# A change to a kernel

A Trainium2 kernel in raw Bass for eight cores. Each change is traced through the code before it is run; then its result is given, and at the end why.

## The inputs

From the reference program:

~~~python
D_MODEL = 1024
BATCH = 2
SEQ = 8192
DEPTH = 2
EPS = 1e-6
NEG_INF = -1e30
CHUNK = 128
A_GROUPS = 4
A_WIDTH = D_MODEL
A_GROUP_DIM = A_WIDTH // A_GROUPS
B_WIDTH = D_MODEL
POOL_WINDOWS = (2, 4, 8, 16)
B_GROUPS = len(POOL_WINDOWS)
B_GROUP_DIM = B_WIDTH // B_GROUPS
MIX0_IN = 3 * A_WIDTH + 2 * B_WIDTH
MIX0_OUT = A_WIDTH + B_WIDTH
N_HEADS = 16
N_KV_HEADS = 4
HEAD_DIM = 64
GQA_GROUP = N_HEADS // N_KV_HEADS
C_WIDTH = N_HEADS * HEAD_DIM
KV_WIDTH = N_KV_HEADS * HEAD_DIM
MIX1_IN = 2 * C_WIDTH + 2 * KV_WIDTH
WINDOW = 128
ATTN_BLOCK = 128
ROPE_THETA = 500000.0
ROT_DIM = HEAD_DIM // 4
kernel_name = "hybrid_gmlp_pool_swa_encoder"
def setup_inputs(seed: int = 0) -> dict:
    key = jax.random.key(seed)
    ks = jax.random.split(key, 16)
    f32 = jnp.float32
    nrm = lambda k, shp, sc: jax.random.normal(k, shp, f32) * sc
    return {
        "x": nrm(ks[0], (BATCH, SEQ, D_MODEL), 1.0),
        "norm_0": 1.0 + nrm(ks[1], (D_MODEL,), 0.05),
        "w_in_0": nrm(ks[2], (D_MODEL, MIX0_IN), D_MODEL ** -0.5),
        "a_v_norm_0": 1.0 + nrm(ks[3], (A_WIDTH,), 0.05),
        "a_spatial_w_0": nrm(ks[4], (A_GROUPS, CHUNK, CHUNK), CHUNK ** -0.5),
        "a_spatial_b_0": 1.0 + nrm(ks[5], (A_GROUPS, CHUNK), 0.1),
        "b_group_w_0": nrm(ks[6], (B_GROUPS, B_GROUP_DIM, B_GROUP_DIM), B_GROUP_DIM ** -0.5),
        "b_scale_0": 1.0 + nrm(ks[7], (B_WIDTH,), 0.05),
        "w_out_0": nrm(ks[8], (MIX0_OUT, D_MODEL), MIX0_OUT ** -0.5),
        "norm_1": 1.0 + nrm(ks[9], (D_MODEL,), 0.05),
        "w_in_1": nrm(ks[10], (D_MODEL, MIX1_IN), D_MODEL ** -0.5),
        "sink_1": nrm(ks[11], (N_HEADS,), 0.5),
        "w_out_1": nrm(ks[12], (C_WIDTH, D_MODEL), C_WIDTH ** -0.5),
        "final_norm": 1.0 + nrm(ks[13], (D_MODEL,), 0.05),
    }
~~~

## The kernel

This version passes the check below. Parts that the changes do not touch are left out, as marked.

~~~python
import numpy as np
import concourse.bass as bass
import concourse.mybir as mybir
from concourse.bass_utils import run_bass_kernel_spmd
from concourse.alu_op_type import AluOpType as ALU
AF = mybir.ActivationFunctionType
F32 = mybir.dt.float32
BF16 = mybir.dt.bfloat16
SBUF_LO = 16512
SBUF_HI = 229344
D = 1024
S_LEN = 8192
NTK = 2304
NTILE = 18
EPS = 1e-6
N_CORES = 8
POOLW = (2, 4, 8, 16)
class Sched:
    def __init__(self, nc):
        self.nc = nc
        self.names = ['pe', 'act', 'dve', 'pool', 'sp']
        self.prog = {e: [] for e in self.names}
        self.cnt = {e: 0 for e in self.names}
        self.sems = {}
        self.known = {e: {} for e in self.names}
        self.lastw = {}
        self.readers = {}
        self.dcount = {}
        self.dkeys = {}
        self.nwaits = 0
    def sem(self, sk):
        if sk not in self.sems:
            self.sems[sk] = self.nc.alloc_semaphore(name=sk.replace(':', '_'))
        return self.sems[sk]
    def _waits(self, eng, reads, writes):
        deps = {}
        def add(sk, v, raw):
            if sk == 'E:' + eng and eng == 'pe':
                return
            if deps.get(sk, 0) < v:
                deps[sk] = v
# ... lines 42 to 60 left out
        return waits
    def _record(self, me, reads, writes):
        for k in reads:
            self.readers.setdefault(k, {})[me[0]] = me[1]
        for k in writes:
            self.lastw[k] = me
            self.readers[k] = {}
    def op(self, eng, fn, reads=(), writes=(), signal=True):
        waits = self._waits(eng, reads, writes)
        sk = 'E:' + eng
        self.sem(sk)
        if signal:
            self.cnt[eng] += 1
            me = (sk, self.cnt[eng])
        else:
            me = (sk, self.cnt[eng] + 1)
        self.prog[eng].append((waits, fn, me if signal else None))
        self._record(me, reads, writes)
    def dma(self, queue, out, in_, reads=(), writes=(), sem=None):
        waits = self._waits(queue, reads, writes)
        sk = 'D:' + sem
        self.sem(sk)
        self.dcount[sk] = self.dcount.get(sk, 0) + 16
        me = (sk, self.dcount[sk])
        self.prog[queue].append((waits, lambda e: e.dma_start(out=out, in_=in_), me))
        self._record(me, reads, writes)
        ks = self.dkeys.setdefault(sk, set())
        ks.update(writes)
        for k in ks:
            if k in self.lastw and self.lastw[k][0] == sk:
                self.lastw[k] = me
    def dma_t(self, out, in_, reads, writes, sem):
        waits = self._waits('sp', reads, writes)
        sk = 'D:' + sem
        self.sem(sk)
        self.dcount[sk] = self.dcount.get(sk, 0) + 16
        me = (sk, self.dcount[sk])
        self.prog['sp'].append((waits, lambda e: e.dma_start_transpose(out=out, in_=in_), me))
        self._record(me, reads, writes)
    def alias(self, new, old):
        m = {}
        for k in old:
            if k in self.lastw:
                sk, v = self.lastw[k]
                m[sk] = max(m.get(sk, 0), v)
            for sk, v in self.readers.get(k, {}).items():
                m[sk] = max(m.get(sk, 0), v)
        for k in new:
            r = self.readers.setdefault(k, {})
            for sk, v in m.items():
                r[sk] = max(r.get(sk, 0), v)
    def wait_all(self, eng, keys):
        waits = self._waits(eng, keys, ())
        self.prog[eng].append((waits, None, None))
    def emit(self, block):
        deco = {'pe': block.tensor, 'act': block.scalar, 'dve': block.vector,
                'pool': block.gpsimd, 'sp': block.sync}
        for e in self.names:
            prog = self.prog[e]
            def body(eng, prog=prog):
                for waits, fn, me in prog:
                    for sk, v in waits:
                        eng.wait_ge(self.sems[sk], v)
                    if fn is not None:
                        inst = fn(eng)
                        if me is not None:
                            inst.then_inc(self.sems[me[0]], 16 if me[0][0] == 'D' else 1)
            deco[e](body)
    def mm(self, out, lhsT, rhs, start, stop, reads, writes, signal=None):
        if signal is None:
            signal = stop
        self.op('pe', lambda e: e.matmul(out, lhsT, rhs, start=start, stop=stop), reads, writes, signal)
    def act(self, out, in_, func, reads, writes, **kw):
        self.op('act', lambda e: e.activation(out=out, in_=in_, func=func, **kw), reads, writes)
    def copy(self, eng, out, in_, reads, writes):
        if eng == 'act':
            self.op('act', lambda e: e.activation(out=out, in_=in_, func=AF.Copy), reads, writes)
        else:
            self.op(eng, lambda e: e.tensor_copy(out=out, in_=in_), reads, writes)
    def tt(self, eng, out, in0, in1, op, reads, writes):
        self.op(eng, lambda e: e.tensor_tensor(out=out, in0=in0, in1=in1, op=op), reads, writes)
    def ts(self, eng, out, in0, s1, s2, op0, op1, reads, writes):
        if op1 is None:
            self.op(eng, lambda e: e.tensor_scalar(out=out, in0=in0, scalar1=s1, scalar2=None, op0=op0),
                    reads, writes)
        else:
            self.op(eng, lambda e: e.tensor_scalar(out=out, in0=in0, scalar1=s1, scalar2=s2, op0=op0, op1=op1),
                    reads, writes)
    def stt(self, out, in0, scalar, in1, op0, op1, reads, writes):
        self.op('dve', lambda e: e.scalar_tensor_tensor(out=out, in0=in0, scalar=scalar, in1=in1,
                                                        op0=op0, op1=op1), reads, writes)
class Region:
    def __init__(self, nc, base, size):
        self.nc, self.base, self.size, self.off = nc, base, size, 0
    def at(self, name, shape, dtype):
        esz = 4 if dtype == F32 else 2
        n = int(np.prod(shape[1:])) * esz
        n = (n + 63) // 64 * 64
        assert self.off + n <= self.size, f"{name}: {self.off + n - self.size} bytes over"
        t = self.nc.alloc_sbuf_tensor_at(name, list(shape), dtype, offset=self.base + self.off)
        self.off += n
        return t
def build():
    nc = bass.Bass("TRN2", target_bir_lowering=False)
    S = Sched(nc)
    def din(name, shape):
        return nc.dram_tensor(name, list(shape), F32, kind="ExternalInput").ap()
# ... lines 168 to 180 left out
    d_gf = din("gf_bc", [128, D])
    d_ident = din("ident", [128, 128])
    d_wsT = din("wsT", [128, 4, 128])
    d_bbc = din("b_bc", [128, 4, 128])
    d_gv = din("gv_col", [128, 8])
    d_bsc = din("bsc_col", [128, 8])
    d_edge = din("edge", [128, 4, 16])
    d_mk = din("masks", [128, 3, 2, 128])
    d_cos = din("cos", [128, NTILE, 16])
    d_sin = din("sin", [128, NTILE, 16])
    d_sink = din("sink_bc", [128, 16])
    out = nc.dram_tensor("out", [16 * 128, D], F32, kind="ExternalOutput").ap()
# ... lines 193 to 195 left out
    sizes[0] = ('C', SBUF_HI - SBUF_LO - total)
    base, at = {}, SBUF_LO
    for name, n in sizes:
        base[name] = (at, n)
        at += n
    def region(name, skip=0, size=None):
        b, n = base[name]
        return Region(nc, b + skip, (n if size is None else skip + size) - skip)
    C = region('C')
    IDF = C.at("IDF", [128, 128], F32)
    ONES = C.at("ONES", [128, 128], F32)
    MHALF = C.at("MHALF", [128, 4], F32)
    ST = C.at("ST", [128, 64], F32)
    R4 = [C.at(f"R4_{i}", [128, 4], F32) for i in range(2)]
    JUNK = C.at("JUNK", [128, D], BF16)
    G0C = C.at("G0C", [128, 8], F32)
    GV = C.at("GV", [128, 8], F32)
    BSC = C.at("BSC", [128, 8], F32)
    EDGE = C.at("EDGE", [128, 4, 16], F32)
    ESK = C.at("ESK", [128, 16], F32)
    DEN = C.at("DEN", [128, 16], F32)
    PS = nc.alloc_psum_tensor("ps", [128, 8, 512], F32)
    PB = [PS[:, i, :] for i in range(8)]
    rr = {'pb': 0, 'st': 0, 'n': 8}
    def next_pb():
        i = rr['pb'] % rr['n']
        rr['pb'] += 1
        return PB[i], f'pb{i}'
    def new_stat():
        i = rr['st']
        rr['st'] += 1
        assert i < 64
        return ST[:, i:i + 1], f'st{i}'
    def rstd_from_sumsq(st, stk):
        S.ts('pool', st, st, 1.0 / D, EPS, ALU.mult, ALU.add, [stk], [stk])
        S.tt('pool', st, st, MHALF[:, 0:1], ALU.pow, [stk, 'mhalf'], [stk])
    def norm_stats(x_ap, xkey):
        st, stk = new_stat()
        S.act(JUNK[:], x_ap, AF.Square, [xkey], ['junk', stk], accum_out=st)
        rstd_from_sumsq(st, stk)
        return st, stk
    GRP = [(0, 272, 256), (256, 512, 512), (768, 512, 512), (1280, 512, 512), (1792, 512, 512)]
    TIL = [(0, t * 128) if t < 2 else (1 + (t - 2) // 4, (t - 2) % 4 * 128) for t in range(NTILE)]
    rh = region('H')
    HT = [rh.at(f"HT{j}", [128, 8, n], BF16) for j, (_, n, _) in enumerate(GRP)]
    rv = region('V')
    XS = [rv.at(f"XS{i}", [128, 8, 512], F32) for i in range(2)]
    X0 = region('V').at("X0", [128, 8, 272], F32)
    VB = region('V').at("VB", [128, NTILE, D], BF16)
    rya = region('YA')
    XS.append(rya.at("XS2", [128, 8, 512], F32))
    SQ = [rya.at(f"SQ{i}", [128, 512], F32) for i in range(4)]
    SA = [rya.at(f"SA{i}", [128, 512], F32) for i in range(2)]
    SB = rya.at("SB", [128, 512], F32)
    DG = rya.at("DG", [128, 512], F32)
    rya = region('YA')
    XB = [rya.at(f"XB{i}", [128, 2320], F32) for i in range(2)]
    TA = rya.at("TA", [128, 2320], F32)
    TB = rya.at("TB", [128, 2320], F32)
    rya, ryb = region('YA'), region('YB')
    YA = [rya.at(f"YA{j}", [128, 8, n], BF16) for j, (_, _, n) in enumerate(GRP)]
    YB = [ryb.at(f"YB{j}", [128, 8, n], BF16) for j, (_, _, n) in enumerate(GRP)]
    rw = region('WA')
    WBG = [rw.at(f"WBG{c}", [128, 8, 128], BF16) for c in range(8)]
    rw = region('WA')
    WV = [rw.at(f"WV{n}", [128, 8, 512], BF16) for n in range(2)]
    WXT = region('WB').at("WXT", [128, 8, 1024], BF16)
    rw = region('WB')
    WUG = [rw.at(f"WUG{i}", [128, 2, 8, 128], BF16) for i in range(3)]
    M1 = [rw.at(f"M1_{i}", [128, 512], F32) for i in range(2)]
    WP = region('WC').at("WP", [128, 8, 1024], BF16)
    WG = region('WG').at("WG", [128, 4, 2, 256], BF16)
    TG = [None, None]
# ... lines 269 to 272 left out
    UC = [rg.at(f"UC{i}", [128, 512], F32) for i in range(2)]
    WO0 = [region('WA').at("WO0A", [128, 8, 1024], BF16), region('WC').at("WO0B", [128, 8, 1024], BF16)]
    WST = C.at("WST", [128, 4, 128], BF16)
    RAK = C.at("RAK", [128, 4, 16], F32)
    BBCat = C.base + C.off
    BBC = C.at("BBC", [128, 4, 128], F32)
    X1 = Region(nc, base['H'][0], base['H'][1] + base['V'][1]).at("X1", [128, NTILE, D], F32)
    def xs(j):
        return XS[j % 3] if j else X0
    def xkey(j, h):
        return f'xs{j % 3}_{h}' if j else f'x0_{h}'
    def load_x(j, after=None):
        if after:
            S.wait_all('sp', [after])
        for h in range(4):
            src = d_xa[j - 1, :, 2 * h:2 * h + 2, :] if j else d_xb[:, 2 * h:2 * h + 2, :]
            S.dma('sp', xs(j)[:, 2 * h:2 * h + 2, :], src, writes=[xkey(j, h)], sem=xkey(j, h))
    def load_wbg(c):
        S.dma('pool', WBG[c][:], d_wbg[c], writes=[f'wbg{c}'], sem=f'wbg{c}')
# ... lines 292 to 297 left out
    for i in range(2):
        S.op('dve', lambda e, i=i: e.memset(R4[i][:], 1.0), writes=[f'r4_{i}'])
    S.wait_all('pool', ['x0_1'])
    for c in range(4):
        load_wbg(c)
# ... lines 303 to 305 left out
        _, n, _ = GRP[j]
# ... lines 307 to 323 left out
    def blocks(n):
        return [(b, min(128, n - 128 * b)) for b in range((n + 127) // 128)]
    def n_col(j):
        _, n, _ = GRP[j]
        sa, sak = SA[j % 2], f'sa{j % 2}'
        r4, r4k = R4[j % 2], f'r4_{j % 2}'
        pc, pck = next_pb()
        for b, m in blocks(n):
            S.mm(pc[0:m, b:b + 1], sa[:, 128 * b:128 * b + m], ONES[:, 0:1], True, True, [sak, 'ones'], [pck],
                 signal=(128 * b + m == n))
        full = n // 128
        S.ts('dve', r4[:, 0:full], pc[:, 0:full], 1.0 / D, EPS, ALU.mult, ALU.add, [pck], [r4k])
        if n % 128:
            m = n % 128
            S.ts('dve', r4[0:m, full:full + 1], pc[0:m, full:full + 1], 1.0 / D, EPS, ALU.mult, ALU.add, [pck], [r4k])
        nb = len(blocks(n))
        S.tt('pool', r4[:, 0:nb], r4[:, 0:nb], MHALF[:, 0:nb], ALU.pow, [r4k, 'mhalf'], [r4k])
        full = n // 128
        S.tt('dve', DG[:, 0:full * 128].rearrange("p (b q) -> p b q", b=full),
             IDF[:].unsqueeze(1).broadcast_to([128, full, 128]),
             r4[:, 0:full].unsqueeze(2).broadcast_to([128, full, 128]), ALU.mult, ['idf', r4k], ['dg'])
        if n % 128:
            m = n % 128
            S.ts('dve', DG[:, full * 128:n], IDF[:, 0:m], r4[:, full:full + 1], None, ALU.mult, None,
                 ['idf', r4k], ['dg'])
    def n_bc(j):
        _, n, _ = GRP[j]
        pr, prk = next_pb()
        S.mm(pr[:, 0:n], ONES[:], DG[:, 0:n], True, True, ['ones', 'dg'], [prk])
        nrm_pr[j] = (pr, prk)
    def n_h(j, kc):
        off, n, _ = GRP[j]
        pr, prk = nrm_pr[j]
        S.stt(HT[j][:, kc, :], xs(j)[:, kc, :], G0C[:, kc:kc + 1], pr[:, 0:n], ALU.mult, ALU.mult,
              [xkey(j, kc // 2), 'g0', prk], [f'ht{j}_{kc}'])
    def gate(j, c):
        off, _, n = GRP[j]
        pg, pgk = next_pb()
        for kc in range(8):
            S.mm(pg[:, 0:n], WBG[c][:, kc, :], HT[j][:, kc, 0:n], kc == 0, kc == 7,
                 [f'ht{j}_{kc}', f'wbg{c}'], [pgk])
        return lambda: S.act(YB[j][:, c, :], pg[:, 0:n], AF.Silu, [pgk], [f'yb{j}_{c}'])
    def fold(m):
        for gp in range(2):
            pw, pwk = next_pb()
            for gi in range(2):
                g = 2 * gp + gi
                for h in range(2):
                    S.mm(pw[:, gi * 256:gi * 256 + 256], WXT[:, 2 * g + h, m * 128:(m + 1) * 128], WG[:, g, h, :],
                         h == 0, h == 1, [f'wxt{g}', 'wg'], [pwk], signal=(gi == 1 and h == 1))
            S.copy('act' if gp else 'dve', WP[:, m, gp * 512:gp * 512 + 512], pw[:, :], [pwk], [f'wp{m}_{gp}'])
    def load_wv(i):
        S.alias([f'wv{i}'], [f'wbg{2 * i}', f'wbg{2 * i + 1}'])
        n, h = i // 2, i % 2
        S.dma('pool', WV[n][:, 4 * h:4 * h + 4, :], d_wv[n, :, 4 * h:4 * h + 4, :], writes=[f'wv{i}'], sem=f'wv{i}')
    def hs(j, *kcs):
        return [lambda kc=kc: n_h(j, kc) for kc in kcs]
    def sqs(j, *kcs):
        return [lambda kc=kc: n_sq(j, kc) for kc in kcs]
    plan = {}
    def put(j, c, *fns):
        plan.setdefault((j, c), []).extend(fns)
    for c in range(4):
        put(0, c, *sqs(1, 2 * c, 2 * c + 1))
    put(0, 3, lambda: n_col(1))
    put(0, 5, lambda: n_bc(1), *hs(1, *range(8)))
    for c, kcs in enumerate(((0, 1, 2), (3, 4, 5), (6, 7))):
        put(1, c, *sqs(2, *kcs))
    put(1, 3, lambda: n_col(2))
    put(1, 5, lambda: n_bc(2), *hs(2, *range(8)))
    for j in (3, 4):
        for i, (a, b) in enumerate(((j - 2, 6), (j - 2, 7), (j - 1, 0), (j - 1, 1))):
            put(a, b, *sqs(j, 2 * i, 2 * i + 1))
        put(j - 1, 3, lambda j=j: n_col(j))
        put(j - 1, 5, lambda j=j: n_bc(j), *hs(j, *range(8)))
    for m in range(8):
        put(4, m, lambda m=m: fold(m))
    for m in range(4):
        put(4, 2 * m + 1, lambda m=m: load_wv(m))
    for kc in range(8):
        n_sq(0, kc)
    n_col(0)
    n_bc(0)
    for kc in range(8):
        n_h(0, kc)
    S.wait_all('pool', ['xs1_1'])
    for c in range(4, 8):
        load_wbg(c)
    load_x(2, 'wbg5')
    S.alias([f'xs0_{h}' for h in range(4)], [f'x0_{h}' for h in range(4)])
    load_x(3, 'xs2_1')
    for j in range(5):
        for c in range(8):
# ... lines 417 to 420 left out
            if (j, c) == (0, 7):
                load_x(4, 'xs0_1')
                S.dma('sp', BSC[:], d_bsc[:, :], writes=['bsc'], sem='c_bsc')
                S.dma('sp', EDGE[:], d_edge[:, :, :], writes=['edge'], sem='c_edge')
                S.dma('sp', BBC[:], d_bbc[:, :, :], writes=['bbc'], sem='c_bbc')
                S.dma('sp', GV[:], d_gv[:, :], writes=['gv'], sem='c_gv')
                S.dma('sp', ESK[:], d_sink[:, :], writes=['esk'], sem='c_esk')
            if (j, c) == (2, 3):
                S.wait_all('pool', ['xs1_1'])
                S.dma('pool', WG[:], d_wg[:, :, :, :], writes=['wg'], sem='c_wg')
                for h in range(4):
                    S.dma('pool', WXT[:, 2 * h:2 * h + 2, :], d_wxt[h], writes=[f'wxt{h}'], sem=f'wxt{h}')
                S.dma('pool', WST[:], d_wsT[:, :, :], writes=['wst'], sem='c_wst')
    for g, w in enumerate(POOLW):
        S.ts('dve', BSC[:, 2 * g:2 * g + 2], BSC[:, 2 * g:2 * g + 2], 1.0 / w, None, ALU.mult, None, ['bsc'], ['bsc'])
    def load_ug(c):
        S.dma('pool', WUG[c % 3][:], d_wug[c], writes=[f'wug{c % 3}'], sem=f'wug{c % 3}')
# ... lines 438 to 444 left out
        for j, (off, n, _) in enumerate(GRP):
# ... lines 446 to 455 left out
    def pooling(c, xi):
# ... lines 457 to 459 left out
        N = NTK + 16
# ... lines 461 to 477 left out
        for j, (off, _, n) in enumerate(GRP):
            S.stt(YB[j][:, c, :], dst[:, 8 + off:8 + off + n], BSC[:, c:c + 1], YB[j][:, c, :], ALU.mult, ALU.mult,
                  [dk, 'bsc', f'yb{j}_{c}'], [f'yb{j}_{c}'])
    def v_tile(t):
        j, off = TIL[t]
        for nb in range(2):
            pv, pvk = next_pb()
            for kc in range(8):
                S.mm(pv[:, :], HT[j][:, kc, off:off + 128], WV[nb][:, kc, :], kc == 0, kc == 7,
                     [f'ht{j}_{kc}', f'wv{2 * nb + kc // 4}'], [pvk])
            S.act(VB[:, t, nb * 512:(nb + 1) * 512], pv[:, :], AF.Gelu_apprx_tanh, [pvk], [f'vb{t}'])
        st, stk = norm_stats(VB[:, t, :], f'vb{t}')
        return lambda: S.act(VB[:, t, :], VB[:, t, :], AF.Copy, [f'vb{t}', stk], [f'vb{t}'], scale=st)
# ... lines 491 to 503 left out
        for _ in range(quota[i]):
# ... lines 505 to 513 left out
    def load_wo0(i):
        S.dma('pool', WO0[i // 4][:, 2 * (i % 4):2 * (i % 4) + 2, :], d_wo0[i], writes=[f'wo0_{i}'], sem=f'wo0_{i}')
    it = 0
    for c in range(8):
        hd = c // 2
        wug, wk = WUG[c % 3], f'wug{c % 3}'
        for j, (off, _, n) in enumerate(GRP):
# ... lines 521 to 533 left out
            for t in range(nt):
                T = off // 128 + t
                S.mm(ps[:, t * 128:(t + 1) * 128], VB[:, T, c * 128:(c + 1) * 128], WST[:, hd, :], True, True,
                     [f'vb{T}', 'wst'], [psk], signal=(t == nt - 1))
            S.stt(M1[i][:, 0:n].rearrange("p (t i) -> p t i", t=nt), ps[:, 0:n].rearrange("p (t i) -> p t i", t=nt),
                  GV[:, c:c + 1], BBC[:, hd:hd + 1, :].broadcast_to([128, nt, 128]), ALU.mult, ALU.add,
                  [psk, 'gv', 'bbc'], [f'm1_{i}'])
            S.tt('pool', M1[i][:, 0:n], M1[i][:, 0:n], UC[i][:, 0:n], ALU.mult, [f'm1_{i}', f'uc{i}'], [f'm1_{i}'])
            S.stt(YA[j][:, c, :], M1[i][:, 0:n], 0.5, TG[i][:, 0:n], ALU.mult, ALU.mult, [f'm1_{i}', f'tg{i}'],
                  [f'ya{j}_{c}'])
        if c + 3 < 8:
            load_ug(c + 3)
# ... lines 546 to 549 left out
    at = 0
    for j, (_, n, _) in enumerate(GRP):
        spans.append((at, at + 16 * n, [f'ht{j}_{kc}' for kc in range(8)]))
        at += 16 * n
# ... lines 554 to 556 left out
    for T in range(1, NTILE + 1):
        lo, hi = 4096 * (T - 1), 4096 * T
        S.alias([f'x1_{T}'], [k for a, z, ks in spans if a < hi and z > lo for k in ks])
    def load_x1(T):
        S.dma('sp', X1[:, T - 1, :], d_x[(T - 1) * 128:T * 128, :], writes=[f'x1_{T}'], sem=f'x1_{T % 6}')
    for T in range(1, 9):
        load_x1(T)
    def grp_keys(nm, j):
        return [f'{nm}{j}_{c}' for c in range(8)]
    def blk(nm, j):
        return base[nm][0] + (4096 + 8192 * (j - 1) if j else 0)
    W1 = {}
    W1N = ['kv', 'q0', 'q1', 'g0', 'g1']
    W1at = {'kv': base['WB'][0], 'q0': base['WB'][0] + 8192, 'q1': blk('YA', 1), 'g0': blk('YB', 1),
            'g1': blk('YA', 2), 'o0': blk('YB', 2), 'o1': blk('YA', 4)}
    for nm, b in W1at.items():
        W1[nm] = nc.alloc_sbuf_tensor_at(f"W1{nm}", [128, 8, 512], BF16, offset=b)
    def load_w1(nm, old):
        S.alias([f'w1{nm}'], old)
        src = d_w1[W1N.index(nm)] if nm in W1N else d_wo1[int(nm[1])]
        for h in range(2):
            S.dma('pool', W1[nm][:, 4 * h:4 * h + 4, :], src[:, 4 * h:4 * h + 4, :], writes=[f'w1{nm}'], sem=f'w1{nm}')
    r = region('WG')
    G1 = r.at("G1", [128, D], F32)
    r = region('L')
    COS = r.at("COS", [128, NTILE, 16], F32)
    SIN = r.at("SIN", [128, NTILE, 16], F32)
    MK = r.at("MK", [128, 3, 2, 128], BF16)
    r = Region(nc, blk('YB', 3), 8192)
    HB1 = r.at("HB1", [128, D], BF16)
    HT1 = [r.at(f"HT1_{i}", [128, 8, 128], BF16) for i in range(3)]
    RAQ = Region(nc, base['C'][0], 1024).at("RAQ", [128, 16, 16], F32)
    r = Region(nc, blk('YA', 3), 8192)
    QKB = r.at("QKB", [128, 20, 64], BF16)
    RB = r.at("RB", [128, 20, 16], F32)
    KT = [r.at(f"KT{i}", [128, 2, 128], BF16) for i in range(4)]
    VV = [r.at(f"VV{i}", [128, 4, 66], BF16) for i in range(4)]
    r = Region(nc, blk('YA', 0), 4096)
    YB1 = r.at("YB1", [128, D], BF16)
    YT = r.at("YT", [128, 8, 128], BF16)
    r = Region(nc, blk('YB', 0), 4096)
    HT1.append(r.at("HT1_3", [128, 8, 128], BF16))
    QT = [r.at("QT0", [128, 8, 128], BF16), None]
    r = Region(nc, blk('YB', 4), 8192 + 16384)
    QT[1] = r.at("QT1", [128, 8, 128], BF16)
    GF = r.at("GF", [128, D], F32)
    OB = [r.at("OB0", [128, D], F32), None]
    SG = [r.at(f"SG{i}", [128, D], BF16) for i in range(2)]
    TGB = [r.at("TGB0", [128, 512], F32), None]
    ORAW = r.at("ORAW", [128, 16, 65], F32)
    TGB[1] = Region(nc, BBCat, 2048).at("TGB1", [128, 512], F32)
    r = region('WC')
    PTG = [r.at(f"PTG{i}", [128, 2, 3, 512], BF16) for i in range(2)]
    OB[1] = r.at("OB1", [128, D], F32)
    S.alias(['g1'], ['uc0', 'uc1'])
    S.dma('sp', G1[:], d_g1[:, :], writes=['g1'], sem='c_g1')
    S.alias(['cos', 'sin', 'mk'], ['tg0', 'tg1'])
    S.dma('sp', COS[:], d_cos[:, :, :], writes=['cos'], sem='c_cos')
    S.dma('sp', SIN[:], d_sin[:, :, :], writes=['sin'], sem='c_sin')
    S.dma('pool', MK[:], d_mk[:, :, :, :], writes=['mk'], sem='c_mk')
    for T in range(9, NTILE + 1):
        load_x1(T)
    wb_keys = ['wug0', 'wug1', 'wug2', 'm1_0', 'm1_1']
    def out0_tile(T):
        t = T - 1
        j, o = TIL[t]
        cs = slice(o, o + 128)
        for nb in range(2):
            po, pok = next_pb()
            for k in range(16):
                y, yk = (YA[j], f'ya{j}_{k}') if k < 8 else (YB[j], f'yb{j}_{k - 8}')
                S.mm(po[:, :], y[:, k % 8, cs], WO0[k // 8][:, k % 8, nb * 512:(nb + 1) * 512], k == 0, k == 15,
                     [yk, f'wo0_{k // 2}'], [pok])
            S.tt('dve', X1[:, t, nb * 512:(nb + 1) * 512], po[:, :], X1[:, t, nb * 512:(nb + 1) * 512], ALU.add,
                 [pok, f'x1_{T}'], [f'x1_{T}'])
    def load_late(T):
        if T == 2:
            load_w1('kv', wb_keys)
            S.alias(['y1_0', 'y1_1', 'yt'], grp_keys('ya', 0))
            S.alias(['ht13', 'qt0'], grp_keys('yb', 0))
        elif T == 4:
            load_w1('q0', wb_keys)
        elif T == 6:
            load_w1('q1', grp_keys('ya', 1))
            load_w1('g0', grp_keys('yb', 1))
        elif T == 10:
            load_w1('g1', grp_keys('ya', 2))
            load_w1('o0', grp_keys('yb', 2))
        elif T == 14:
            S.alias(['hb1', 'ht10', 'ht11', 'ht12'], grp_keys('yb', 3))
            S.alias(['ra0', 'ra1'], ['idf', 'ones'])
            S.alias(['qknk', 'qkn0', 'qkn1', 'qkrk', 'qkr0', 'qkr1', 'rbk', 'rb0', 'rb1'] +
                    [f'{nm}{i}' for nm in ('kt', 'vv', 'vones') for i in range(4)], grp_keys('ya', 3))
            for i in range(4):
                S.op('pool', lambda e, i=i: e.memset(VV[i][:, :, 64:65], 2.0), writes=[f'vones{i}'])
        elif T == 18:
            load_w1('o1', grp_keys('ya', 4))
            S.alias(['qt1', 'gf', 'ob0'] + [f'sg{i}_{h}' for i in range(2) for h in range(2)] +
                    ['tgb0'] + [f'oraw{g}' for g in range(4)], grp_keys('yb', 4) + [f'wo0_{i}' for i in range(4)])
            S.alias(['tgb1'], ['bbc'])
            S.dma('sp', GF[:], d_gf[:, :], writes=['gf'], sem='c_gf')
            S.alias([f'ptg{p}_{j}' for p in range(2) for j in range(3)] + ['ob1'], [f'wo0_{i}' for i in range(4, 8)])
    S.act(ESK[:], ESK[:], AF.Exp, ['esk'], ['esk'])
    S.ts('dve', ESK[:], ESK[:], 2.0, None, ALU.mult, None, ['esk'], ['esk'])
    ring = {'sc': 0, 'pr': 0}
    BANK_PO = 4
    b_st = {}
    def proj_bank():
        i = 5 + ring['pr'] % 3
        ring['pr'] += 1
        return PB[i], f'pb{i}'
    def b_s(T):
        b_st[T] = norm_stats(X1[:, T - 1, :], f'x1_{T}')
    def b_h(T):
        st, stk = b_st[T]
        S.stt(HB1[:], X1[:, T - 1, :], st, G1[:], ALU.mult, ALU.mult, [f'x1_{T}', stk, 'g1'], ['hb1'])
    def b_htr(T):
        HTt, htk = HT1[(T - 1) % 4], f'ht1{(T - 1) % 4}'
        S.dma_t(HTt[:, :, :], HB1[:, :], ['hb1'], [htk], 't' + htk)
    def b_proj(T, nm):
        HTt, htk = HT1[(T - 1) % 4], f'ht1{(T - 1) % 4}'
        p, pk = proj_bank()
        for kc in range(8):
            S.mm(p[:, :], HTt[:, kc, :], W1[nm][:, kc, :], kc == 0, kc == 7, [htk, f'w1{nm}'], [pk])
        return p, pk
    def b_rot(T, p4, pk, hs, nh, tag):
        cosb = COS[:, T - 1:T, :].broadcast_to([128, nh, 16])
        sinb = SIN[:, T - 1:T, :].broadcast_to([128, nh, 16]).rearrange("p h (t d) -> p h t d", t=2)
        swp = p4[:, :, 0:16].rearrange("p h (t d) -> p h t d", t=2)[:, :, ::-1, :]
        ra = RAK[:, :, :] if tag == 'k' else RAQ[:, hs, :]
        S.tt('dve', ra, p4[:, :, 0:16], cosb, ALU.mult, [pk, 'cos'], ['ra' + tag])
        S.tt('dve', RB[:, hs, :].rearrange("p h (t d) -> p h t d", t=2), swp, sinb, ALU.mult, [pk, 'sin'], ['rb' + tag])
        S.tt('pool', QKB[:, hs, 0:16], ra, RB[:, hs, :], ALU.add, ['ra' + tag, 'rb' + tag], ['qkr' + tag])
    def b_kv(T):
        p, pk = b_proj(T, 'kv')
        S.copy('act', VV[T % 4][:, :, 0:64], p[:, 256:512].rearrange("p (g d) -> p g d", g=4), [pk], [f'vv{T % 4}'])
        p4 = p[:, 0:256].rearrange("p (g d) -> p g d", g=4)
        S.copy('act', QKB[:, 16:20, 16:64], p4[:, :, 16:64], [pk], ['qknk'])
        b_rot(T, p4, pk, slice(16, 20), 4, 'k')
    def b_q(T, qb):
        p, pk = b_proj(T, f'q{qb}')
        p4 = p.rearrange("p (i d) -> p i d", i=8)
        S.copy('act', QKB[:, qb * 8:qb * 8 + 8, 16:64], p4[:, :, 16:64], [pk], [f'qkn{qb}'])
        b_rot(T, p4, pk, slice(qb * 8, qb * 8 + 8), 8, f'{qb}')
    def b_g(T, gb):
        sg, sgk = SG[T % 2], f'sg{T % 2}_{gb}'
        p, pk = b_proj(T, f'g{gb}')
        tg, tgk = TGB[gb], f'tgb{gb}'
        S.act(tg[:], p[:, :], AF.Tanh, [pk], [tgk], scale=0.5)
        S.stt(sg[:, gb * 512:(gb + 1) * 512], tg[:], 1.0, p[:, :], ALU.add, ALU.mult, [tgk, pk], [sgk])
    def b_ktr(T):
        S.dma_t(KT[T % 4][:, :, :], QKB[:, 16:20, :].rearrange("p h d -> p (h d)"), ['qknk', 'qkrk'],
                [f'kt{T % 4}'], f'tkt{T % 4}')
    def b_qtr(T):
        S.dma_t(QT[T % 2][:, :, :], QKB[:, 0:16, :].rearrange("p h d -> p (h d)"),
                ['qkn0', 'qkr0', 'qkn1', 'qkr1'], [f'qt{T % 2}'], f'tqt{T % 2}')
    def b_sc(Tq, pr, j):
        qt, qtk = QT[Tq % 2], f'qt{Tq % 2}'
        Tk = Tq - 1 + j
        b0 = 2 * (ring['sc'] % 2)
        ring['sc'] += 1
        ptg, ptgk = PTG[pr], f'ptg{pr}_{j}'
        pks = [f'pb{b0}', f'pb{b0 + 1}']
        for gi in range(2):
            S.mm(PB[b0 + gi], KT[Tk % 4][gi * 64:gi * 64 + 64, pr, :],
                 qt[gi * 64:gi * 64 + 64, 4 * pr:4 * pr + 4, :].rearrange("p c q -> p (c q)"), True, True,
                 [f'kt{Tk % 4}', qtk], [pks[gi]], signal=(gi == 1))
        S.act(ptg[:, :, j, :], PS[:, b0:b0 + 2, :], AF.Exp, pks, [ptgk], scale=0.125)
        if j != 1:
            mk = MK[:, 1 if Tq == 2 else (2 if Tq == 17 else 0), j // 2:j // 2 + 1, :]
            v = ptg[:, :, j, :].rearrange("p g (h q) -> p g h q", h=4)
            S.tt('dve', v, v, mk.unsqueeze(1).broadcast_to([128, 2, 4, 128]), ALU.mult, [ptgk, 'mk'], [ptgk])
    def b_av(Tq, g):
        pr, gi = g // 2, g % 2
        po, pok = (PB[BANK_PO], f'pb{BANK_PO}') if Tq < 17 else proj_bank()
        for hh in range(4):
            for j in range(3):
                Tk = Tq - 1 + j
                S.mm(po[:, hh * 65:(hh + 1) * 65], PTG[pr][:, gi, j, hh * 128:(hh + 1) * 128],
                     VV[Tk % 4][:, g, 0:65], j == 0, j == 2,
                     [f'ptg{pr}_{j}', f'vv{Tk % 4}', f'vones{Tk % 4}'], [pok], signal=(hh == 3 and j == 2))
        S.copy('act', ORAW[:, g * 4:(g + 1) * 4, :], po[:, 0:260].rearrange("p (h d) -> p h d", h=4),
               [pok], [f'oraw{g}'])
    def b_norm(Tq, pr):
        sg, sgk = SG[Tq % 2], f'sg{Tq % 2}_{pr}'
        hs = slice(pr * 8, pr * 8 + 8)
        ok = [f'oraw{2 * pr}', f'oraw{2 * pr + 1}']
        S.tt('dve', DEN[:, hs], ORAW[:, hs, 64], ESK[:, hs], ALU.add, ok + ['esk'], [f'den{pr}'])
        S.op('dve', lambda e: e.reciprocal(out=DEN[:, hs], in_=DEN[:, hs]), [f'den{pr}'], [f'den{pr}'])
        S.tt('dve', ORAW[:, hs, 0:64], ORAW[:, hs, 0:64], DEN[:, hs].unsqueeze(2).broadcast_to([128, 8, 64]),
             ALU.mult, ok + [f'den{pr}'], ok)
        y = YB1[:, pr * 512:(pr + 1) * 512].rearrange("p (h d) -> p h d", h=8)
        S.tt('pool' if pr == 0 else 'dve', y, ORAW[:, hs, 0:64],
             sg[:, pr * 512:(pr + 1) * 512].rearrange("p (h d) -> p h d", h=8), ALU.mult, ok + [sgk], [f'y1_{pr}'])
    def b_ytr(Tq):
        S.dma_t(YT[:, :, :], YB1[:, :], ['y1_0', 'y1_1'], ['yt'], 'tyt')
    def b_out(Tq, nb):
        ob, obk = OB[Tq % 2], f'ob{Tq % 2}'
        p, pk = proj_bank()
        for c in range(8):
            S.mm(p[:, :], YT[:, c, :], W1[f'o{nb}'][:, c, :], c == 0, c == 7, ['yt', f'w1o{nb}'], [pk])
        S.tt('dve', ob[:, nb * 512:(nb + 1) * 512], p[:, :], X1[:, Tq - 1, nb * 512:(nb + 1) * 512],
             ALU.add, [pk, f'x1_{Tq}'], [obk])
        if nb == 1:
            b_st[f'f{Tq}'] = norm_stats(ob[:], obk)
    def b_fin(Tq):
        ob, obk = OB[Tq % 2], f'ob{Tq % 2}'
        st, stk = b_st[f'f{Tq}']
        S.stt(ob[:], ob[:], st, GF[:], ALU.mult, ALU.mult, [obk, stk, 'gf'], [obk])
        S.dma('sp', out[(Tq - 2) * 128:(Tq - 1) * 128, :], ob[:], reads=[obk], writes=[f'out{Tq}'], sem=f'out{Tq % 2}')
    def b_ytr_last(pr):
        S.dma_t(HT1[1][:, 4 * pr:4 * pr + 4, :], YB1[:, pr * 512:(pr + 1) * 512], [f'y1_{pr}'], ['ht11', f'yl{pr}'],
                f'tyl{pr}')
    def b_out_last():
        ob = OB[1]
        ps = [proj_bank() for _ in range(2)]
        for pr in range(2):
            for nb, (p, pk) in enumerate(ps):
                for c in range(4 * pr, 4 * pr + 4):
                    S.mm(p[:, :], HT1[1][:, c, :], W1[f'o{nb}'][:, c, :], c == 0, c == 7, [f'yl{pr}', f'w1o{nb}'], [pk])
        parts = []
        for nb, (p, pk) in enumerate(ps):
            cs = slice(nb * 512, (nb + 1) * 512)
            S.tt('dve', ob[:, cs], p[:, :], X1[:, 16, cs], ALU.add, [pk, 'x1_17'], [f'obl{nb}'])
            st, stk = new_stat()
            S.act(JUNK[:, cs], ob[:, cs], AF.Square, [f'obl{nb}'], ['junk', stk], accum_out=st)
            parts.append((st, stk))
        for nb in range(2):
            cs = slice(nb * 512, (nb + 1) * 512)
            S.tt('dve', TGB[nb][:], ob[:, cs], GF[:, cs], ALU.mult, [f'obl{nb}', 'gf'], [f'tgb{nb}'])
        (st, stk), (s2, s2k) = parts
        S.tt('pool', st, st, s2, ALU.add, [stk, s2k], [stk])
        rstd_from_sumsq(st, stk)
        rows = slice(15 * 128, 16 * 128)
        S.act(TGB[0][:], TGB[0][:], AF.Copy, ['tgb0', stk], ['tgb0'], scale=st)
        S.dma('sp', out[rows, 0:512], TGB[0][:], reads=['tgb0'], writes=['out17'], sem='out1')
        S.ts('dve', TGB[1][:], TGB[1][:], st, None, ALU.mult, None, ['tgb1', stk], ['tgb1'])
        S.dma('sp', out[rows, 512:1024], TGB[1][:], reads=['tgb1'], writes=['out17b'], sem='outb')
    for T in range(1, 15):
        out0_tile(T)
        b_s(T)
        load_late(T)
    rr['n'] = 4
    b_h(1)
    out0_tile(15)
    b_s(15)
    b_htr(1)
    b_h(2)
    out0_tile(16)
    b_s(16)
    b_kv(1)
    b_htr(2)
    b_h(3)
    out0_tile(17)
    b_ktr(1)
    b_kv(2)
    b_htr(3)
    b_h(4)
    b_q(2, 0)
    b_q(2, 1)
    b_s(17)
    b_ktr(2)
    b_htr(4)
    b_qtr(2)
    out0_tile(18)
    load_late(18)
    b_kv(3)
    b_s(18)
    b_ktr(3)
    for Tq in range(2, 18):
        kv, q, prev, last = Tq + 2 <= 18, Tq + 1 <= 17, Tq > 2, Tq == 17
        if prev:
            b_ytr(Tq - 1)
        b_sc(Tq, 0, 1)
        b_sc(Tq, 0, 0)
        if kv:
            b_kv(Tq + 2)
        if last:
            b_g(Tq, 0)
        b_sc(Tq, 0, 2)
        if q:
            b_q(Tq + 1, 0)
        if kv:
            b_ktr(Tq + 2)
        b_sc(Tq, 1, 1)
        if q:
            b_q(Tq + 1, 1)
        if last:
            b_g(Tq, 1)
        b_sc(Tq, 1, 0)
        b_av(Tq, 0)
        if Tq + 3 <= 18:
            b_h(Tq + 3)
        if q:
            b_qtr(Tq + 1)
        if not last:
            b_g(Tq, 0)
        b_sc(Tq, 1, 2)
        if Tq + 3 <= 18:
            b_htr(Tq + 3)
        if last:
            b_out(Tq - 1, 0)
        b_av(Tq, 1)
        if not last:
            b_g(Tq, 1)
        b_norm(Tq, 0)
        if last:
            b_ytr_last(0)
        elif prev:
            b_out(Tq - 1, 0)
        b_av(Tq, 2)
        if prev:
            b_out(Tq - 1, 1)
        if Tq > 3:
            b_fin(Tq - 2)
        b_av(Tq, 3)
        b_norm(Tq, 1)
    b_ytr_last(1)
    b_fin(16)
    b_out_last()
    S.wait_all('sp', [f'out{Tq}' for Tq in range(2, 18)] + ['out17b'])
    return finish(nc, S)
def finish(nc, S):
    with nc.Block() as block:
        S.emit(block)
    return nc
def _perm_q(w):
    w = w.copy()
    q = w[:, 0:1024].reshape(1024, 16, 64)
    order = []
    for pr in range(2):
        for i in range(4):
            order += [8 * pr + i, 8 * pr + 4 + i]
    w[:, 0:1024] = q[:, order].reshape(1024, 1024)
    return w
def _prep(inputs):
    f = lambda a: np.ascontiguousarray(np.asarray(a, dtype=np.float32))
    x = f(inputs["x"])
    w0 = f(inputs["w_in_0"])
    w1 = _perm_q(f(inputs["w_in_1"]))
    wo0 = f(inputs["w_out_0"])
    wo1 = f(inputs["w_out_1"])
    def rows(a):
        return a.reshape(-1, 128, a.shape[1]).transpose(1, 0, 2)
    common = {
# ... lines 902 to 907 left out
        "wo0": f(np.stack([rows(wo0[i * 256:(i + 1) * 256]) for i in range(8)])),
        "w1": f(np.stack([rows(w1[:, o:o + 512]) for o in (1024, 0, 512, 1536, 2048)])),
        "wo1": f(np.stack([rows(wo1[:, n * 512:(n + 1) * 512]) for n in range(2)])),
        "g0_col": f(f(inputs["norm_0"]).reshape(8, 128).T),
# ... lines 912 to 945 left out
        edge = np.ones((128, 4, 16), np.float32)
# ... lines 947 to 959 left out
_NC_CACHE = {}
def kernel(**inputs):
    maps = _prep(inputs)
    if "nc" not in _NC_CACHE:
        _NC_CACHE["nc"] = build()
    nc = _NC_CACHE["nc"]
    res = run_bass_kernel_spmd(nc, maps, core_ids=list(range(N_CORES)))
    outp = np.empty((2, S_LEN, D), np.float32)
    for c in range(N_CORES):
        b, q = c // 4, c % 4
        outp[b, q * 2048:(q + 1) * 2048] = res.results[c]["out"]
    return outp
~~~

## The check

Each version is built for the chip and then run in the instruction-level simulator with its race detector on. The run must end, and the outputs must be finite and agree with the reference within bounds. A version can fail by a data race, a semaphore race, a deadlock, NaN or inf, wrong values, a read of memory that it has not written, or a refusal by the build. The simulator fills memory that was never written with NaN and refuses most reads of bytes that still belong to an earlier tile.

## Change 1, to the kernel above

~~~diff
--- before.py
+++ after.py
@@ -130,6 +130,8 @@
         if signal is None:
             signal = stop
         self.op('pe', lambda e: e.matmul(out, lhsT, rhs, start=start, stop=stop), reads, writes, signal)
+    def tr(self, out, in_, ident, reads, writes, signal=True):
+        self.op('pe', lambda e: e.transpose(out, in_, ident), list(reads) + ['ident'], writes, signal)
     def act(self, out, in_, func, reads, writes, **kw):
         self.op('act', lambda e: e.activation(out=out, in_=in_, func=func, **kw), reads, writes)
     def copy(self, eng, out, in_, reads, writes):
@@ -211,6 +213,7 @@
     G0C = C.at("G0C", [128, 8], F32)
     GV = C.at("GV", [128, 8], F32)
     BSC = C.at("BSC", [128, 8], F32)
+    EDGEat = C.base + C.off
     EDGE = C.at("EDGE", [128, 4, 16], F32)
     ESK = C.at("ESK", [128, 16], F32)
     DEN = C.at("DEN", [128, 16], F32)
@@ -387,15 +390,14 @@
         put(0, c, *sqs(1, 2 * c, 2 * c + 1))
     put(0, 3, lambda: n_col(1))
     put(0, 5, lambda: n_bc(1), *hs(1, *range(8)))
-    for c, kcs in enumerate(((0, 1, 2), (3, 4, 5), (6, 7))):
-        put(1, c, *sqs(2, *kcs))
-    put(1, 3, lambda: n_col(2))
-    put(1, 5, lambda: n_bc(2), *hs(2, *range(8)))
+    put(0, 7, *sqs(2, 0, 1, 2, 3))
+    put(1, 0, *sqs(2, 4, 5, 6, 7))
     for j in (3, 4):
-        for i, (a, b) in enumerate(((j - 2, 6), (j - 2, 7), (j - 1, 0), (j - 1, 1))):
+        for i, (a, b) in enumerate(((j - 2, 5), (j - 2, 6), (j - 2, 7), (j - 1, 0))):
             put(a, b, *sqs(j, 2 * i, 2 * i + 1))
-        put(j - 1, 3, lambda j=j: n_col(j))
-        put(j - 1, 5, lambda j=j: n_bc(j), *hs(j, *range(8)))
+    for j in (2, 3, 4):
+        put(j - 1, 2, lambda j=j: n_col(j))
+        put(j - 1, 4, lambda j=j: n_bc(j), *hs(j, *range(8)))
     for m in range(8):
         put(4, m, lambda m=m: fold(m))
     for m in range(4):
@@ -572,12 +574,14 @@
     for nm, b in W1at.items():
         W1[nm] = nc.alloc_sbuf_tensor_at(f"W1{nm}", [128, 8, 512], BF16, offset=b)
     def load_w1(nm, old):
-        S.alias([f'w1{nm}'], old)
+        if old:
+            S.alias([f'w1{nm}_{h}' for h in range(2)], old)
         src = d_w1[W1N.index(nm)] if nm in W1N else d_wo1[int(nm[1])]
         for h in range(2):
-            S.dma('pool', W1[nm][:, 4 * h:4 * h + 4, :], src[:, 4 * h:4 * h + 4, :], writes=[f'w1{nm}'], sem=f'w1{nm}')
+            S.dma('pool', W1[nm][:, 4 * h:4 * h + 4, :], src[:, 4 * h:4 * h + 4, :], writes=[f'w1{nm}_{h}'], sem=f'w1{nm}_{h}')
     r = region('WG')
     G1 = r.at("G1", [128, D], F32)
+    IDENT = Region(nc, EDGEat, 256).at("IDENT", [128, 128], BF16)
     r = region('L')
     COS = r.at("COS", [128, NTILE, 16], F32)
     SIN = r.at("SIN", [128, NTILE, 16], F32)
@@ -613,6 +617,8 @@
     S.alias(['cos', 'sin', 'mk'], ['tg0', 'tg1'])
     S.dma('sp', COS[:], d_cos[:, :, :], writes=['cos'], sem='c_cos')
     S.dma('sp', SIN[:], d_sin[:, :, :], writes=['sin'], sem='c_sin')
+    S.alias(['ident'], ['edge'])
+    S.dma('pool', IDENT[:], d_ident[:, :], writes=['ident'], sem='c_idb')
     S.dma('pool', MK[:], d_mk[:, :, :, :], writes=['mk'], sem='c_mk')
     for T in range(9, NTILE + 1):
         load_x1(T)
@@ -650,7 +656,7 @@
             for i in range(4):
                 S.op('pool', lambda e, i=i: e.memset(VV[i][:, :, 64:65], 2.0), writes=[f'vones{i}'])
         elif T == 18:
-            load_w1('o1', grp_keys('ya', 4))
+            S.alias(['w1o1_0', 'w1o1_1'], grp_keys('ya', 4))
             S.alias(['qt1', 'gf', 'ob0'] + [f'sg{i}_{h}' for i in range(2) for h in range(2)] +
                     ['tgb0'] + [f'oraw{g}' for g in range(4)], grp_keys('yb', 4) + [f'wo0_{i}' for i in range(4)])
             S.alias(['tgb1'], ['bbc'])
@@ -677,7 +683,7 @@
         HTt, htk = HT1[(T - 1) % 4], f'ht1{(T - 1) % 4}'
         p, pk = proj_bank()
         for kc in range(8):
-            S.mm(p[:, :], HTt[:, kc, :], W1[nm][:, kc, :], kc == 0, kc == 7, [htk, f'w1{nm}'], [pk])
+            S.mm(p[:, :], HTt[:, kc, :], W1[nm][:, kc, :], kc == 0, kc == 7, [htk, f'w1{nm}_{kc // 4}'], [pk])
         return p, pk
     def b_rot(T, p4, pk, hs, nh, tag):
         cosb = COS[:, T - 1:T, :].broadcast_to([128, nh, 16])
@@ -754,39 +760,56 @@
         ob, obk = OB[Tq % 2], f'ob{Tq % 2}'
         p, pk = proj_bank()
         for c in range(8):
-            S.mm(p[:, :], YT[:, c, :], W1[f'o{nb}'][:, c, :], c == 0, c == 7, ['yt', f'w1o{nb}'], [pk])
+            S.mm(p[:, :], YT[:, c, :], W1[f'o{nb}'][:, c, :], c == 0, c == 7, ['yt', f'w1o{nb}_{c // 4}'], [pk])
         S.tt('dve', ob[:, nb * 512:(nb + 1) * 512], p[:, :], X1[:, Tq - 1, nb * 512:(nb + 1) * 512],
              ALU.add, [pk, f'x1_{Tq}'], [obk])
-        if nb == 1:
-            b_st[f'f{Tq}'] = norm_stats(ob[:], obk)
+    def b_fst(Tq):
+        b_st[f'f{Tq}'] = norm_stats(OB[Tq % 2][:], f'ob{Tq % 2}')
     def b_fin(Tq):
         ob, obk = OB[Tq % 2], f'ob{Tq % 2}'
         st, stk = b_st[f'f{Tq}']
         S.stt(ob[:], ob[:], st, GF[:], ALU.mult, ALU.mult, [obk, stk, 'gf'], [obk])
         S.dma('sp', out[(Tq - 2) * 128:(Tq - 1) * 128, :], ob[:], reads=[obk], writes=[f'out{Tq}'], sem=f'out{Tq % 2}')
-    def b_ytr_last(pr):
-        S.dma_t(HT1[1][:, 4 * pr:4 * pr + 4, :], YB1[:, pr * 512:(pr + 1) * 512], [f'y1_{pr}'], ['ht11', f'yl{pr}'],
-                f'tyl{pr}')
-    def b_out_last():
-        ob = OB[1]
-        ps = [proj_bank() for _ in range(2)]
-        for pr in range(2):
-            for nb, (p, pk) in enumerate(ps):
-                for c in range(4 * pr, 4 * pr + 4):
-                    S.mm(p[:, :], HT1[1][:, c, :], W1[f'o{nb}'][:, c, :], c == 0, c == 7, [f'yl{pr}', f'w1o{nb}'], [pk])
+    def b_norm_last(g):
+        hs = slice(g * 4, g * 4 + 4)
+        cs = slice(g * 256, (g + 1) * 256)
+        sgk = f'sg1_{g // 2}'
+        S.tt('dve', DEN[:, hs], ORAW[:, hs, 64], ESK[:, hs], ALU.add, [f'oraw{g}', 'esk'], [f'den{g}'])
+        S.op('dve', lambda e: e.reciprocal(out=DEN[:, hs], in_=DEN[:, hs]), [f'den{g}'], [f'den{g}'])
+        S.tt('dve', ORAW[:, hs, 0:64], ORAW[:, hs, 0:64], DEN[:, hs].unsqueeze(2).broadcast_to([128, 4, 64]),
+             ALU.mult, [f'oraw{g}', f'den{g}'], [f'oraw{g}'])
+        S.tt('dve', YB1[:, cs].rearrange("p (h d) -> p h d", h=4), ORAW[:, hs, 0:64],
+             SG[1][:, cs].rearrange("p (h d) -> p h d", h=4), ALU.mult, [f'oraw{g}', sgk], [f'yl{g}', f'y1_{g // 2}'])
+    ps_last = []
+    def b_ytr_last(g):
+        p, pk = proj_bank()
+        pt = p.bitcast(BF16)
+        for c in range(2):
+            S.tr(pt[:, c * 128:(c + 1) * 128], YB1[:, g * 256 + c * 128:g * 256 + (c + 1) * 128], IDENT[:], [f'yl{g}'], [pk],
+                 signal=(c == 1))
+        S.copy('act', HT1[1][:, 2 * g:2 * g + 2, :].rearrange("p c q -> p (c q)"), pt[:, 0:256], [pk], ['ht11', f'ytl{g}'])
+    def b_out_last(g):
+        if not ps_last:
+            ps_last.extend((PB[i], f'pb{i}') for i in (0, 1))
+        for nb, (p, pk) in enumerate(ps_last):
+            for c in range(2 * g, 2 * g + 2):
+                S.mm(p[:, :], HT1[1][:, c, :], W1[f'o{nb}'][:, c, :], c == 0, c == 7, [f'ytl{g}', f'w1o{nb}_{c // 4}'], [pk])
+    def b_end():
+        ob = X1[:, 16, :]
         parts = []
-        for nb, (p, pk) in enumerate(ps):
+        for nb, (p, pk) in enumerate(ps_last):
             cs = slice(nb * 512, (nb + 1) * 512)
             S.tt('dve', ob[:, cs], p[:, :], X1[:, 16, cs], ALU.add, [pk, 'x1_17'], [f'obl{nb}'])
             st, stk = new_stat()
             S.act(JUNK[:, cs], ob[:, cs], AF.Square, [f'obl{nb}'], ['junk', stk], accum_out=st)
             parts.append((st, stk))
+        (st, stk), (s2, s2k) = parts
+        S.ts('pool', st, st, 1.0 / D, EPS, ALU.mult, ALU.add, [stk], [stk])
         for nb in range(2):
             cs = slice(nb * 512, (nb + 1) * 512)
             S.tt('dve', TGB[nb][:], ob[:, cs], GF[:, cs], ALU.mult, [f'obl{nb}', 'gf'], [f'tgb{nb}'])
-        (st, stk), (s2, s2k) = parts
-        S.tt('pool', st, st, s2, ALU.add, [stk, s2k], [stk])
-        rstd_from_sumsq(st, stk)
+        S.stt(st, s2, 1.0 / D, st, ALU.mult, ALU.add, [stk, s2k], [stk])
+        S.tt('pool', st, st, MHALF[:, 0:1], ALU.pow, [stk, 'mhalf'], [stk])
         rows = slice(15 * 128, 16 * 128)
         S.act(TGB[0][:], TGB[0][:], AF.Copy, ['tgb0', stk], ['tgb0'], scale=st)
         S.dma('sp', out[rows, 0:512], TGB[0][:], reads=['tgb0'], writes=['out17'], sem='out1')
@@ -798,31 +821,31 @@
         load_late(T)
     rr['n'] = 4
     b_h(1)
+    b_htr(1)
     out0_tile(15)
     b_s(15)
-    b_htr(1)
     b_h(2)
+    b_kv(1)
+    b_htr(2)
+    b_ktr(1)
     out0_tile(16)
     b_s(16)
-    b_kv(1)
-    b_htr(2)
     b_h(3)
-    out0_tile(17)
-    b_ktr(1)
+    b_htr(3)
     b_kv(2)
-    b_htr(3)
-    b_h(4)
     b_q(2, 0)
     b_q(2, 1)
+    b_ktr(2)
+    b_qtr(2)
+    out0_tile(17)
     b_s(17)
-    b_ktr(2)
+    b_h(4)
     b_htr(4)
-    b_qtr(2)
+    b_kv(3)
+    b_ktr(3)
     out0_tile(18)
+    b_s(18)
     load_late(18)
-    b_kv(3)
-    b_s(18)
-    b_ktr(3)
     for Tq in range(2, 18):
         kv, q, prev, last = Tq + 2 <= 18, Tq + 1 <= 17, Tq > 2, Tq == 17
         if prev:
@@ -834,6 +857,8 @@
         if last:
             b_g(Tq, 0)
         b_sc(Tq, 0, 2)
+        if Tq > 3:
+            b_fst(Tq - 2)
         if q:
             b_q(Tq + 1, 0)
         if kv:
@@ -857,12 +882,32 @@
         if last:
             b_out(Tq - 1, 0)
         b_av(Tq, 1)
-        if not last:
-            b_g(Tq, 1)
+        if Tq == 2:
+            load_w1('o1', None)
+        if last:
+            b_norm_last(0)
+            b_norm_last(1)
+            b_av(Tq, 2)
+            b_out(Tq - 1, 1)
+            b_norm_last(2)
+            b_av(Tq, 3)
+            b_ytr_last(0)
+            b_ytr_last(1)
+            b_ytr_last(2)
+            b_norm_last(3)
+            b_out_last(0)
+            b_out_last(1)
+            b_out_last(2)
+            b_fin(Tq - 2)
+            b_ytr_last(3)
+            b_fst(Tq - 1)
+            b_out_last(3)
+            b_fin(Tq - 1)
+            b_end()
+            break
+        b_g(Tq, 1)
         b_norm(Tq, 0)
-        if last:
-            b_ytr_last(0)
-        elif prev:
+        if prev:
             b_out(Tq - 1, 0)
         b_av(Tq, 2)
         if prev:
@@ -871,9 +916,6 @@
             b_fin(Tq - 2)
         b_av(Tq, 3)
         b_norm(Tq, 1)
-    b_ytr_last(1)
-    b_fin(16)
-    b_out_last()
     S.wait_all('sp', [f'out{Tq}' for Tq in range(2, 18)] + ['out17b'])
     return finish(nc, S)
 def finish(nc, S):
~~~

### Trace

1. The diff in order.
- `tr` adds a PE transpose that reads key `ident`.
- `EDGEat` records the offset of EDGE. IDENT is placed there later.
- The plan moves n_sq(2) to (0,7) and (1,0), n_col(2..4) to c=2, n_bc/n_h to c=4, and the n_sq of groups 3 and 4 one slot earlier.
- `load_w1` gets keys and semaphores per half, `w1{nm}_{h}`, and may skip its alias.
- IDENT is cast-loaded on the pool queue under key `ident`.
- The o1 load moves from `load_late(18)` to Tq==2.
- `norm_stats` of OB moves into `b_fst`.
- The last tile becomes `b_norm_last`, `b_ytr_last` by PE, `b_out_last` on banks 0 and 1, and `b_end` in place in X1.
- The order of the opening around tiles 15 to 18 changes, and so does the tail.

2. Plan. SA and R4 alternate by j%2. n_sq(3) writes SA[1] at (1,5),(1,6),(1,7),(2,0), after n_col(1) at (0,3), and n_col(3) at (2,2) reads it. n_sq(4) writes SA[0] at (2,5),(2,6),(2,7),(3,0), after n_col(2) at (1,2) read it; n_col(4) is at (3,2). Each kc sequence still ascends. DG: n_col(2) writes at (1,2), n_bc(2) reads at (1,4), and n_col(3) comes at (2,2). Buffers: load_x(4) refills XS1 at (0,7), and its last old readers are n_h(1) at (0,5). XS2 and XS0 are queued before the loop. HT2 is written at (1,4), before gate(2,·). The n_sq body is left out, so its inner scratch keys are not judged.

3. IDENT. Is there room? EDGE is 4·16·4 = 256 bytes, and 128 bf16 is 256 bytes, so `Region(nc, EDGEat, 256)` fits and ESK is untouched. `S.alias(['ident'], ['edge'])` turns recorded accesses of edge into readers, which the DMA's `writes=['ident']` waits for. The pooling body is left out; edge is loaded under that key. The cast from fp32 to bf16 runs on the pool queue, where the Trainium skill's DMA page allows casts. `tr` appends `'ident'` to its reads, so the data has landed before use.

4. Weight halves. Each W1 half has its own semaphore and key. Readers use `w1{nm}_{kc // 4}` in b_proj and the same with c in b_out and b_out_last: chunks 0 to 3 are half 0, 4 to 7 half 1. No printed reader keeps the old name. Half the semaphores are new (7 more), tyl0 and tyl1 go, c_idb comes; a count of all names gives 96, below the 256 on the core, of which some are reserved.

5. Late o1. Does `load_w1('o1', None)` lose its protection? `load_late(18)` runs `S.alias(['w1o1_0', 'w1o1_1'], grp_keys('ya', 4))` after out0_tile(18), and nothing resets those readers before the DMA at Tq=2. The first read is b_out(2,1) at Tq=3, later in emission order.

6. Opening order. ht10 to ht12, hb1, QKB, RB, KT and VV are aliased at T=14; ht13 and qt0 at T=2; RAQ (`ra0`, `ra1`) at T=14. Tile 15 lies in group 4, so blocks YA3 and YB3 (tiles 11 to 14) are finished with. HB1 runs h1,t1,h2,t2,h3,t3,h4,t4, each write waiting for the previous transpose's read. QKB's k part runs kv1,ktr1,kv2,ktr2,kv3,ktr3. q0 and q1 were loaded at T=4 and 6. Buffers in the YB4 region (SG, QT1, TGB0, ORAW) are first used in the loop, after `load_late(18)`. Projections take banks 5 to 7, and out0 tiles take 0 to 3 because `rr['n'] = 4`; every bank is keyed.

7. b_fst. At Tq=4 it fills f2, and b_fin(2) follows in that iteration. At Tq=17 it fills f15 before b_fin(15), then b_fst(16) precedes b_fin(16). b_out(16,0) and b_out(16,1) both precede b_fst(16). OB[(Tq−1)%2] is written while fst reads the other one. Stats: 18 for V, 18 for x1, 15 finals, 2 last give 53, under 64.

8. DEN keys. den2 is a new key on columns 8:12, which b_norm(16,1) wrote under den1. Is this an unordered same-engine hazard? b_norm_last(1) writes `den1` first and so waits for b_norm(16,1)'s last den1 reader on DVE. b_norm_last(2) and (3) stand behind that wait on the same queue, so the old accesses are complete. That holds as long as `_waits` gives DVE its own waits, and the printed part skips only pe. ORAW keys are per g. YB1 is written under `y1_{g // 2}` too, which waits for b_ytr(16)'s DMA read and for the pool write of y1_0. SG[1] matches 17%2, and both b_g(17,·) come earlier.

9. PE transposes. Input, identity and the bitcast output are all bf16; the Trainium skill's PSUM page has transposes write the input dtype. Output runs are 128 elements at byte offsets 0 and 256, even and aligned. The second `tr` signals, and ACT copies under the bank key. Chunk 2g+c of HT1[1] receives columns g·256+c·128 of YB1, the layout W1o expects. The last old reader of ht11 is b_kv(18) at Tq=16 (17%4=1); b_q(17) and b_g(17) use HT1[0]. Key `ht11` makes the copies wait for it.

10. Accumulation in banks 0 and 1. b_out_last(0) has start at c=0 for both; (1), (2) and (3) continue, with stop at c=7. Does something clear those bits between? Transpose 3 interleaves but takes a bank of 5 to 7. The last b_sc(17,1,2) exp read may cover banks 0 and 1; keys pb0 and pb1 make the first matmul wait for it. The partial matmuls carry no signal. Could an engine wait for their promised count in a cycle? They only read `ytl{g}` and weights, which nobody rewrites, and the first reader of pb0 comes after its signalled stop matmul. The remaining dependencies point back in emission order, so no cycle appears.

11. b_end writes X1[:,16,:] under `obl{nb}`, which does not name the earlier x1_17 readers. Could ACT's square in b_s(17) still be reading? b_h(17) on DVE waited for that statistic through pool, and it precedes on the same queue. b_h(17)'s own read finished long before: PE projections of tile 17 depend on its output, and DVE waited for them. The add itself is in place at equal indices. Arithmetic: st/D+EPS on pool, then `S.stt(st, s2, 1.0 / D, st, ...)` adds s2/D, then pow. EPS enters once. TGB is keyed.

12. Output semaphores. out17 uses out1 while out15 may be in flight. Does any wait accept a mixed count? The final wait asks for the total, and no later writer of ob1 waits for the middle value. b_fin(16) on out0 comes after b_out(16,0), which waited for out14. The `break` skips only b_norm(17), the old b_av calls and b_fin(15), all issued inside the block.

13. Weighing. No fault emerged. The riskiest new access is the write into X1[:,16] under an untracked key; `[f'x1_{T}', stk, 'g1']` in b_h closes it. Next is the DEN split, closed by the den1 wait. Some risk remains in the left-out n_sq and pooling lines and in the builder's handling of the bitcast transpose. The forecast is a pass.

Verdict before the run: it passes the check (chance of passing: 85 in 100).

### Result

The version passed the check. It also gave the right result on a Trainium2 chip.

## Why change 1 passed

A near version failed with a data race:

~~~text
RaceCondition: Single-core race (core 0)
WRITE(OB1_157) without proper synchronization with prior op READ(OB1_157) that updates D_out1 to 112, but this WRITE only waited on D_out1 >= 96. The prior op is SDMA packets on HWDGE queue of SP (qSPDynamicHW) engines 0,1,2,3,4,5,6,7,8,9,10,11,12,13,14,15 (#127 on engine 0).
Prior Instruction I-9433 :  SP DMACopy out=[dt.float32@out_set+1703936:[[1024, 128], [1, 1024]]] in=[dt.float32@OB1_157_set:[[1024, 128], [1, 1024]]] queue=qSPDynamicHW mode=Copy oob_is_err=True cce_op=AluOpType.bypass single_packet=False ant_dge_precooked=True  update:S[D_out1]+=16
[cut]
~~~

From that version to this one:

~~~diff
--- before.py
+++ after.py
@@ -796,5 +796,5 @@
                 S.mm(p[:, :], HT1[1][:, c, :], W1[f'o{nb}'][:, c, :], c == 0, c == 7, [f'ytl{g}', f'w1o{nb}_{c // 4}'], [pk])
     def b_end():
-        ob = OB[1]
+        ob = X1[:, 16, :]
         parts = []
         for nb, (p, pk) in enumerate(ps_last):
~~~

The easiest place to break is the sum of the last tile in `b_end`. It writes under `obl{nb}`, a key no earlier access of either buffer carries, so the tracker adds no wait for old readers. `ob = X1[:, 16, :]` keeps it right: no DMA reads that slice. Its earlier readers are `b_s(17)`, whose statistic `b_h(17)` waited for, and `b_h(17)` on DVE, whose result went through the transpose and projections that DVE later waited on.

The near version has `ob = OB[1]`. OB1 is the source of the output DMA of `b_fin(15)`: offset 1703936 is 13·128·1024, and the odd tiles 3 to 15 make seven DMAs, 7·16 = 112. The write had only `D_out1 >= 96`, tile 13's DMA. Nothing ordered it behind tile 15's read. The deciding rule is in code and message: an engine's write needs a wait that covers the earlier DMA read, and key `obl{nb}` does not name `ob1`.

The kernel before the change also wrote `OB[1]` under `obl{nb}`. Likely its protection was `b_ytr_last(1)`, a DMA transpose issued later on SP, whose semaphore PE, and through PE DVE, waited for. The Trainium skill says a later descriptor's completion on one engine queue means earlier ones have finished reading. The change replaces those transposes by PE ones.

The trace in hindsight. The forecast was right. Step 11 decided it: it finds the untracked write to `X1[:,16,:]` and closes both old readers. No step compares this with `OB[1]` or notes that the removed SP transposes likely ordered that buffer's reuse. Step 10 is false in "The last b_sc(17,1,2) exp read may cover banks 0 and 1": 16·6 = 96 calls, index 95 is odd, so it uses banks 2 and 3; `b_sc(17, 1, 0)`, index 94, uses 0 and 1, and the keys pb0 and pb1 cover it. Step 12 is false in saying that the `break` skips only b_norm(17), the old b_av calls and b_fin(15): it also skips the old `b_out(Tq - 1, 0)`, `b_out(Tq - 1, 1)` and `b_g(Tq, 1)`. That does no harm, because `b_out(16, 1)` is issued inside the block, `b_out(16, 0)` and `b_g(17, 1)` earlier in the iteration, and b_norm(17) is replaced by the `b_norm_last` calls. Steps 8 and 12 rest on the left-out part of `_waits`, step 2 on n_sq, step 3 on pooling. The pass and the chip result settle the doubt over the bitcast transpose.

To carry over. When DMA transposes at a kernel's tail are replaced by engine work, check each buffer that is rewritten under a new key against output DMAs still reading it, since the removed DMAs may have supplied the only ordering.
